# A change to a kernel

A Trainium2 kernel in Tile. Each change is traced through the code before it is run; then its result is given, and at the end why.

## The inputs

From the reference program:

~~~python
D_MODEL = 2048
BATCH = 1
SEQ = 256
DEPTH = 1
CTX_LEN = 256
GRID_W = 64
HEAD_DIM = D_MODEL // 16
N_HEADS_A = 8
N_KV_A = 2
GQA_GROUP = N_HEADS_A // N_KV_A
WINDOW = 128
BLOCK = 128
N_HEADS_B = 8
NB_ROWS = 8
NB_COLS = 16
D_FF = ((8 * D_MODEL // 3 + 255) // 256) * 256
CONV_W = 3
ROPE_BASE = 10000.0
EPS = 1e-6
NEG_INF = -1e30
W_QA = N_HEADS_A * HEAD_DIM
W_KA = N_KV_A * HEAD_DIM
W_B = N_HEADS_B * HEAD_DIM
SPLIT_WIDTHS = (W_QA, W_KA, W_KA, W_B, W_B, W_B, D_MODEL, D_MODEL)
SPLIT_POINTS = tuple(sum(SPLIT_WIDTHS[:i + 1]) for i in range(len(SPLIT_WIDTHS) - 1))
D_IN = sum(SPLIT_WIDTHS)
kernel_name = 'hybrid_dit_window_gqa_natten_convffn'
_drawn_inputs = setup_inputs
def setup_inputs(seed: int = 0) -> dict:
    key = jax.random.key(seed)
    ks = jax.random.split(key, 20)
    def nrm(k, shape, scale):
        return jax.random.normal(k, shape, jnp.float32) * scale
    def gain(k):
        return 1.0 + nrm(k, (DEPTH, D_MODEL), 0.05)
    return {
        'x': nrm(ks[0], (BATCH, SEQ, D_MODEL), 1.0),
        'c': nrm(ks[1], (BATCH, D_MODEL), 1.0),
        'ctx': nrm(ks[2], (BATCH, CTX_LEN, D_MODEL), 1.0),
        'c_ctx': nrm(ks[3], (D_MODEL,), 1.0),
        'w_mod': nrm(ks[4], (DEPTH, D_MODEL, 6 * D_MODEL), D_MODEL ** -0.5),
        'b_mod': nrm(ks[5], (DEPTH, 6 * D_MODEL), 0.01),
        'g_attn_pre': gain(ks[6]),
        'g_attn_post': gain(ks[7]),
        'g_ffn_pre': gain(ks[8]),
        'g_ffn_post': gain(ks[9]),
        'w_in': nrm(ks[10], (DEPTH, D_MODEL, D_IN), D_MODEL ** -0.5),
        'sink_a': nrm(ks[11], (DEPTH, N_HEADS_A), 1.0),
        'rpb_b': nrm(ks[12], (DEPTH, N_HEADS_B, 2 * NB_ROWS - 1, 2 * NB_COLS - 1), 0.5),
        'w_br_a': nrm(ks[13], (DEPTH, W_QA, D_MODEL), W_QA ** -0.5),
        'w_br_b': nrm(ks[14], (DEPTH, W_B, D_MODEL), W_B ** -0.5),
        'w_o': nrm(ks[15], (DEPTH, D_MODEL, D_MODEL), D_MODEL ** -0.5),
        'w_up': nrm(ks[16], (DEPTH, D_MODEL, 2 * D_FF), D_MODEL ** -0.5),
        'conv_w': nrm(ks[17], (DEPTH, CONV_W, 2 * D_FF), CONV_W ** -0.5),
        'conv_b': nrm(ks[18], (DEPTH, 2 * D_FF), 0.01),
        'w_down': nrm(ks[19], (DEPTH, D_FF, D_MODEL), D_FF ** -0.5),
    }
def setup_inputs(seed=0):
    import zlib
    import numpy as np
    out = dict(_drawn_inputs(seed))
    spreads = {}
    factors = {'b_mod': 2.933, 'sink_a': 8.0, 'conv_b': 8.0}
    for name, (base, spread) in spreads.items():
        noise = np.random.default_rng([zlib.crc32(name.encode()), seed]).standard_normal(out[name].shape)
        drawn = base * np.exp(spread * noise) if base else spread * noise
        out[name] = jnp.asarray(drawn.astype(out[name].dtype))
    for name, factor in factors.items():
        out[name] = (out[name] * factor).astype(out[name].dtype)
    return out
~~~

## The kernel

This version passes the check below. Parts that the changes do not touch are left out, as marked.

~~~python
from contextlib import ExitStack
import numpy as np
import concourse.bass as bass
import concourse.tile as tile
from concourse import mybir
from concourse._compat import with_exitstack
from concourse.masks import make_identity
F32 = mybir.dt.float32
F32R = mybir.dt.float32r
AF = mybir.ActivationFunctionType
ALU = mybir.AluOpType
P = 128
D = 2048
KT = D // P
S = 256
L = 256
T2 = S + L
HD = 128
NHA, NKVA, NHB = 8, 2, 8
GRP = NHA // NKVA
DFF = 5632
FT = DFF // P
NMOD = 96
EPS = 1e-6
NEG = -1e30
SCALE = HD ** -0.5
C_BMOD = 0
C_GPRE1 = 96
C_GPOST1 = 112
C_GPRE2 = 128
C_GPOST2 = 144
C_CW = 160
C_CB = C_CW + 3 * 2 * FT
C_SINK = C_CB + 2 * FT
NCOL = C_SINK + NHA
B_V = 0
B_Q = 10
B_BR = B_Q + 16
B_WO = B_BR + 48
B_UP = B_WO + 16
B_DN = B_UP + 88
NBLK = B_DN + 44
NK1 = 6
NK2 = NKVA + NHB - NK1
KW = (NKVA + NHB) * P
@with_exitstack
def layer_kernel(ctx, tc, xc, xt, ccol, crow, wm_sc, wm_sh, wm_b, cols, wk, ws, rope, rot, mask_a, bias_b, out):
    nc = tc.nc
    sync = nc.sync
    cp = ctx.enter_context(tc.tile_pool(name="cp", bufs=1))
    wp = ctx.enter_context(tc.tile_pool(name="wp", bufs=2))
    up = ctx.enter_context(tc.tile_pool(name="up", bufs=2))
    ps = ctx.enter_context(tc.tile_pool(name="ps", bufs=1, space=bass.MemoryType.PSUM))
    def acc(name):
        return ps.tile([P, 512], F32, tag="a", bufs=6, name=name)
    def bank(name):
        return ps.tile([P, 512], F32, tag="b", bufs=2, name=name)
    col = cp.tile([P, NCOL], F32, name="col")
    cc = cp.tile([P, KT, 32], F32, name="cc")
    ident = cp.tile([P, P], F32, name="ident")
    ones = cp.tile([P, P], F32, name="ones")
    modx = cp.tile([P, 64], F32, name="modx")
    gcol = cp.tile([P, 2, KT], F32, name="gcol")
    bgc = cp.tile([P, KT], F32, name="bgc")
    eps = cp.tile([P, 1], F32, name="eps")
    nc.gpsimd.memset(cc, 0.0)
    nc.gpsimd.memset(ones, 1.0)
    nc.gpsimd.memset(eps, EPS)
    make_identity(nc, ident)
# ... lines 70 to 80 stand in the diff
        return v
    def split(hi, lo, src):
        nc.scalar.activation(hi, src, AF.Copy)
        nc.vector.tensor_tensor(out=lo, in0=src, in1=hi, op=ALU.subtract)
    def halves(r):
        n = r.shape[-1]
        h = wp.tile([P, 2048], F32R, tag="wh", bufs=2, name=f"wh{nraw[0]}")
# ... lines 88 to 95 stand in the diff
            w = slice((k0 + i) * step + off, (k0 + i) * step + off + P)
            nc.tensor.matmul(pt[:, :], wh[:, w], a, start=first and i == 0, stop=False, skip_group_check=True)
            nc.tensor.matmul(pt[:, :S], wl[:, w], a[:, 0], start=False, stop=last and i == n - 1, skip_group_check=True)
    def add_halves(out_, pt, nm):
        t = up.tile([P, S], F32, tag="half", bufs=2, name=f"half_{nm}")
        nc.scalar.activation(t[:], pt[:, S:], AF.Copy)
        nc.vector.tensor_tensor(out=out_, in0=pt[:, :S], in1=t[:], op=ALU.add)
# ... lines 103 to 114 stand in the diff
        r = pool.tile([P, D], F32, tag="crb", bufs=1, name=f"crb{nmod[0]}")
        sync.dma_start(out=r, in_=crow.partition_broadcast(P))
        nc.scalar.activation(r[:], r[:], AF.Silu)
        return r
    def gain_row(i, j0, g0, dst):
        g = up.tile([P, KT], F32, tag="half", bufs=2, name=f"gr{i}")
        nc.vector.tensor_tensor(
            out=g[:], in0=modx[:, j0 : j0 + KT], in1=col[:, C_BMOD + 32 + j0 : C_BMOD + 32 + j0 + KT], op=ALU.add)
        nc.vector.tensor_tensor(out=g[:], in0=g[:], in1=col[:, g0 : g0 + KT], op=ALU.mult)
        pt = bank(f"ptg{i}")
        nc.tensor.transpose(pt[:KT, :P], g[:], ident[:])
        e = up.tile([P, P], F32, tag="half", bufs=2, name=f"ge{i}")
        nc.scalar.activation(e[:KT, :], pt[:KT, :P], AF.Copy)
        sync.dma_start(out=ggd[i], in_=e[:KT, :])
        sync.dma_start(out=dst, in_=ggd[i].rearrange("a b -> (a b)").partition_broadcast(P))
    zs = ExitStack()
    with ExitStack() as mx:
        hp = mx.enter_context(tc.tile_pool(name="hp", bufs=1))
        hx = hp.tile([P, KT, 2, S], F32R, name="hx")
# ... lines 134 to 147 stand in the diff
            kv = at.enter_context(ExitStack())
            hcp = kv.enter_context(tc.tile_pool(name="hcp", bufs=1))
            hc = hcp.tile([P, KT, 2, L], F32R, name="hc")
            shc = hcp.tile([P, KT, 32], F32, name="shc")
            hh = (hx, hc)
            st = kv.enter_context(ExitStack())
            sp = st.enter_context(tc.tile_pool(name="sp", bufs=1, side="right"))
            xn = sp.tile([P, KT, T2], F32, name="xn")
            ssq = sp.tile([P, T2], F32, name="ssq")
            rs = sp.tile([P, T2], F32, name="rs")
            Gc = sp.tile([P, KT, 2], F32, name="Gc")
            nc.gpsimd.memset(ssq, 0.0)
            nc.gpsimd.memset(shc, 0.0)
# ... lines 161 to 168 stand in the diff
                    nc.tensor.matmul(
                        pm[32 * j : 32 * j + 32, :P], cc[:, q, :], r[:, q * P : q * P + P], start=q < 4, stop=q >= KT - 4)
                ev = sp.tile([P, P], F32, tag="ev", bufs=2, name=f"ev{k}")
                nc.scalar.activation(ev[:], pm[:, :P], AF.Copy)
                pt = bank(f"ptm{k}")
                nc.tensor.transpose(pt[:, :P], ev[:], ident[:])
                red = sp.tile([P, 2], F32, tag="red", bufs=2, name=f"red{k}")
                nc.vector.tensor_reduce(
                    out=red[:], in_=pt[:, :P].rearrange("p (j w) -> p w j", j=4)[:, 0:2, :],
                    axis=mybir.AxisListType.X, op=ALU.add)
                nc.vector.tensor_scalar(
                    out=Gc[:, k, :], in0=red[:], scalar1=col[:, C_GPRE1 + k : C_GPRE1 + k + 1],
                    scalar2=bgc[:, k : k + 1], op0=ALU.mult, op1=ALU.add)
                hf = sp.tile([P, T2], F32, tag="hf", bufs=2, name=f"hg{k}")
                for v in range(2):
                    nc.vector.tensor_scalar(
                        out=hf[:, v * S : v * S + S], in0=xn[:, k, v * S : v * S + S], scalar1=Gc[:, k, v : v + 1],
                        scalar2=None, op0=ALU.mult)
                for v in range(2):
                    split(hh[v][:, k, 0], hh[v][:, k, 1], hf[:, v * S : v * S + S])
                sq = sp.tile([P, T2], F32, tag="sq", bufs=2, name=f"sq{k}")
                nc.scalar.activation(sq[:], xn[:, k], AF.Square)
                nc.gpsimd.tensor_tensor(out=ssq[:], in0=ssq[:], in1=sq[:], op=ALU.add)
            def keys(pk, wh, wl, o, k):
                w = slice(o, o + P)
                for a, wt in ((0, wh), (1, wh), (0, wl)):
                    for v in range(2):
                        nc.tensor.matmul(
# ... lines 197 to 211 stand in the diff
                    keys(pk[i], wh, wl, (k % 2) * NK1 * P + i * P, k)
            pss = bank("pss")
            nc.tensor.matmul(pss[:], ones[:], ssq[:], start=True, stop=True)
# ... lines 215 to 249 stand in the diff
                    h_ = hf[:, v * S : v * S + S]
                    nc.vector.tensor_scalar(
                        out=h_, in0=xn[:, k, v * S : v * S + S], scalar1=Gc[:, k, v : v + 1],
                        scalar2=shc[:, k, v : v + 1], op0=ALU.mult, op1=ALU.add)
                    split(hh[v][:, k, 0], hh[v][:, k, 1], h_)
            for i in range(NK2):
                nc.vector.tensor_tensor(out=kT[:, NK1 + i], in0=pk[i][:], in1=rs[:], op=ALU.mult)
# ... lines 257 to 263 stand in the diff
                for _ in range(n):
                    k = nkc[0]
                    nkc[0] += 1
                    r = raw_block(wk[k], (P, KW))
                    for j in range(4):
                        n_ = min(384, KW - 384 * j)
                        nc.tensor.matmul(
                            pc[32 * j : 32 * j + 32, :n_], shc[:, k, :], r[:, 384 * j : 384 * j + n_],
                            start=k == 0, stop=k == KT - 1)
            nb = 0
# ... lines 274 to 281 stand in the diff
                            src, t0 = hh[i // 2], (i % 2) * P
                            for q, (a, wt) in enumerate(((0, wh), (1, wh), (0, wl))):
# ... lines 284 to 303 stand in the diff
                            o_ = (i % 3) * P + 32 * (i // 3) + v
                            nc.vector.tensor_scalar(
                                out=kT[:, i, v * S : v * S + S], in0=kT[:, i, v * S : v * S + S],
                                scalar1=kb[:, o_ : o_ + 1], scalar2=None, op0=ALU.add)
# ... lines 308 to 313 stand in the diff
            mk = at2.tile([P, 2, T2], F32, bufs=1, name="mk")
            bb = [at2.tile([P, 2, T2], F32, bufs=1, name=f"bb{i}") for i in range(2)]
# ... lines 316 to 348 stand in the diff
                        scalar=col[:, C_SINK + hd : C_SINK + hd + 1] if is_a else -3.0e38, accum_out=m)
                    nc.vector.tensor_scalar(out=nm, in0=m, scalar1=-1.0, scalar2=None, op0=ALU.mult)
                    nc.scalar.activation(sm[:], sm[:], AF.Exp, bias=nm, accum_out=z)
                    if is_a:
                        nc.scalar.activation(ez, col[:, C_SINK + hd : C_SINK + hd + 1], AF.Exp, bias=nm)
# ... lines 354 to 393 stand in the diff
            split(zz[:, j, 0], zz[:, j, 1], sg[0][:])
        br.close()
    nc.vector.tensor_tensor(
        out=modx[:, 16:48], in0=modx[:, 16:48], in1=col[:, C_BMOD + 48 : C_BMOD + 80], op=ALU.add)
# ... lines 398 to 408 stand in the diff
                    for t in range(2):
                        for q, (a, wt) in enumerate(((0, wh), (1, wh), (0, wl))):
                            nc.tensor.matmul(
# ... lines 412 to 438 stand in the diff
            for t in range(2):
                cs = slice(c * 512, c * 512 + 512)
                nc.vector.scalar_tensor_tensor(
                    out=x1[:, t, cs], in0=yg[:, t, cs], scalar=r[:, 0, t : t + 1], in1=x1[:, t, cs],
# ... lines 443 to 448 stand in the diff
            nc.scalar.activation(yg[:, 0, cs], x1[:, 0, cs], AF.Copy, scale=r[:, 1, 0:1])
            nc.vector.tensor_scalar(
                out=yg[:, 1, cs], in0=x1[:, 1, cs], scalar1=r[:, 1, 1:2], scalar2=None, op0=ALU.mult)
            for b in range(2):
                pt = bank(f"ptx{c}_{b}")
                for f in range(2):
                    for t in range(2):
                        o_ = c * 512 + (2 * b + f) * P
                        nc.tensor.transpose(
                            pt[:, f * S + t * P : f * S + t * P + P], yg[:, t, o_ : o_ + P], ident[:])
                for f in range(2):
                    j = 4 * c + 2 * b + f
                    g_, s_ = gcol[:, 1, j : j + 1], modx[:, 16 + j : 17 + j]
                    nc.scalar.activation(h2[:, j, 0], pt[:, f * S : f * S + S], AF.Identity, scale=g_, bias=s_)
                    t_ = up.tile([P, S], F32, tag="half", bufs=2, name=f"h2t{j}")
                    nc.vector.tensor_scalar(
# ... lines 465 to 475 stand in the diff
            out=a[:, 1:], in0=u[:, : S - 1], scalar=cw[0], in1=a[:, 1:], op0=ALU.mult, op1=ALU.add)
        nc.vector.scalar_tensor_tensor(
            out=a[:, : S - 1], in0=u[:, 1:], scalar=cw[2], in1=a[:, : S - 1], op0=ALU.mult, op1=ALU.add)
        return a
    def gate(j, a, g):
        nc.scalar.activation(g[:], g[:], AF.Silu)
        nc.vector.tensor_tensor(out=a[:], in0=a[:], in1=g[:], op=ALU.mult)
# ... lines 483 to 489 stand in the diff
                mm2(pu[i], wh, wl, h2, kk, 1, k, k == 0, k == KT - 1, step=512, off=i * P)
    for j in range(2):
        a, g = (conv(pu[2 * j + i], j + i * FT, i) for i in range(2))
        gate(j, a, g)
# ... lines 494 to 512 stand in the diff
            cs = slice(c * 512, c * 512 + 512)
            nc.vector.scalar_tensor_tensor(
                out=x1[:, t, cs], in0=yg[:, t, cs], scalar=r[:, t : t + 1], in1=x1[:, t, cs],
                op0=ALU.mult, op1=ALU.add)
            (sync if t else nc.scalar).dma_start(out=out[:, t, cs], in_=x1[:, t, cs])
def _constants():
    half = HD // 2
    n = half // 2
    inv = (np.float32(10000.0) ** (-np.arange(n, dtype=np.float32) / np.float32(n))).astype(np.float32)
    t = np.arange(S)
    cos, sin = np.empty((HD, S), np.float32), np.empty((HD, S), np.float32)
    for a, pos in ((0, t // 64), (half, t % 64)):
        ang = inv[:, None] * pos.astype(np.float32)[None, :]
        for b, sgn in ((0, -1.0), (n, 1.0)):
            cos[a + b : a + b + n] = np.cos(ang)
            sin[a + b : a + b + n] = sgn * np.sin(ang)
    sc = np.float32(SCALE)
    rope = np.ascontiguousarray(np.stack([cos * sc, sin * sc, cos, sin], axis=1)).astype(np.float32)
    rot = np.zeros((HD, HD), np.float32)
    for a in (0, half):
        for i in range(n):
            rot[a + n + i, a + i] = 1.0
            rot[a + i, a + n + i] = 1.0
    q, k = np.arange(S)[:, None], np.arange(S)[None, :]
    m = np.where(np.abs(k - q) <= 128, 0.0, NEG).astype(np.float32)
    mask = np.zeros((P, 2, T2), np.float32)
    mask[:, :, :S] = m.reshape(2, P, S).transpose(1, 0, 2)
    qr, qc, kr, kc = q // 64, q % 64, k // 64, k % 64
    dr = kr - qr + 7
    dc = np.clip(kc - qc, -15, 15) + 15
    st = np.clip(qc - 8, 0, 48)
    ok = (kc >= st) & (kc < st + 16)
    return rope, rot, mask, dr, dc, ok
_INS = ["xc", "xt", "ccol", "crow", "wm_sc", "wm_sh", "wm_b", "cols", "wk", "ws", "rope", "rot", "mask_a", "bias_b"]
def _layout(x, c, ctx, c_ctx, w_mod, b_mod, g_attn_pre, g_attn_post, g_ffn_pre, g_ffn_post,
            w_in, sink_a, rpb_b, w_br_a, w_br_b, w_o, w_up, conv_w, conv_b, w_down):
    f = lambda a: np.asarray(a)
    x, ctx, w_mod, w_in = f(x)[0], f(ctx)[0], f(w_mod)[0], f(w_in)[0]
    rope, rot, mask, dr, dc, ok = _constants()
    def feat(a):
        return a.T.reshape(KT, P, -1).transpose(1, 0, 2)
    def cols_of(v):
        return v.reshape(-1, P).T
    def units(w):
        k, n = w.shape
        return w.reshape(k // P, P, n // P, P).transpose(2, 1, 0, 3)
    o = {}
    xf, cf = feat(x), feat(ctx)
    o["xc"] = np.concatenate([xf, cf], axis=2)
    o["xt"] = x.reshape(2, P, D).transpose(1, 0, 2)
    o["ccol"] = np.stack([cols_of(f(c)[0]), cols_of(f(c_ctx))], axis=2)
    o["crow"] = f(c)[0]
    o["wm_sh"] = w_mod[:, :2048].reshape(KT, P, D)
    o["wm_sc"] = units(w_mod[:, 2048:4096]).reshape(KT, P, D)
    o["wm_b"] = w_mod[:, 4096:].T.reshape(64, P, D)
    cw = f(conv_w)[0].reshape(3, 2 * FT, P).transpose(2, 1, 0).reshape(P, 3 * 2 * FT)
    o["cols"] = np.concatenate(
        [cols_of(f(b_mod)[0]), cols_of(f(g_attn_pre)[0]), cols_of(f(g_attn_post)[0]), cols_of(f(g_ffn_pre)[0]),
         cols_of(f(g_ffn_post)[0]), cw, cols_of(f(conv_b)[0]), np.broadcast_to(f(sink_a)[0][None, :], (P, NHA))],
        axis=1)
    ws = np.empty((NBLK, P, 2048), w_in.dtype)
    qa, ka, va, qb, kb, vb, ga, gb = np.split(w_in, np.cumsum([1024, 256, 256, 1024, 1024, 1024, 2048])[:7], axis=1)
    flat = lambda a: a.reshape(-1, P, 2048)
    o["wk"] = np.concatenate([kb, ka], axis=1).reshape(KT, P, KW)
    def slabs(w, n):
        k = 2048 // n
        return w.reshape(-1, k, P, w.shape[1] // n, n).transpose(3, 0, 2, 1, 4).reshape(-1, P, 2048)
    v = np.concatenate([va, vb], axis=1)
    ws[B_V : B_V + 8] = slabs(v[:, :1024], 512)
    ws[B_V + 8 : B_Q] = slabs(v[:, 1024:], 256)
    ws[B_Q : B_Q + 8] = flat(units(qa))
    ws[B_Q + 8 : B_BR] = flat(units(qb))
    br = ws[B_BR:B_WO].reshape(KT, 3, P, 2048)
    br[:, 0] = flat(units(ga))
    br[:, 1] = flat(units(gb))
    br[:, 2, :, :1024] = units(f(w_br_a)[0]).reshape(KT, P, 1024)
    br[:, 2, :, 1024:] = units(f(w_br_b)[0]).reshape(KT, P, 1024)
    ws[B_WO:B_UP] = slabs(f(w_o)[0], 512)
    wu = f(w_up)[0]
    first = np.concatenate([wu[:, i * P + q * DFF : i * P + q * DFF + P] for i in range(2) for q in range(2)], axis=1)
    ws[B_UP : B_UP + 4] = slabs(first, 512)
    u = flat(units(wu))
    ws[B_UP + 4 : B_DN : 2] = u[2:FT]
    ws[B_UP + 5 : B_DN : 2] = u[FT + 2 :]
    ws[B_DN:] = slabs(f(w_down)[0], 512)
    o["ws"] = ws
    o["rope"], o["rot"], o["mask_a"] = rope, rot, mask
    bias = np.where(ok[None], f(rpb_b)[0][:, dr, dc], np.float32(NEG)).astype(np.float32)
    o["bias_b"] = bias.reshape(NHB, 2, P, S).transpose(0, 2, 1, 3)
    return {k: np.ascontiguousarray(o[k]) for k in _INS}
def kernel(**inputs):
# ... lines 604 to 610 left out
    for name in _INS:
        a = laid[name]
        arrays[f"in_{name}_dram"] = a
        args.append(nc.dram_tensor(f"in_{name}_dram", a.shape, _mybir.dt.from_np(a.dtype), kind="ExternalInput").ap())
    args.append(nc.dram_tensor("out_0_dram", (P, 2, D), _mybir.dt.from_np(np.dtype("float32")), kind="ExternalOutput").ap())
# ... lines 616 to 619 left out
    return np.ascontiguousarray(got.transpose(1, 0, 2).reshape(1, S, D))
~~~

## The check

Each version is built for the chip and then run in the instruction-level simulator with its race detector on. The run must end, and the outputs must be finite and agree with the reference within bounds. A version can fail by a data race, a semaphore race, a deadlock, NaN or inf, wrong values, a read of memory that it has not written, or a refusal by the build. The simulator fills memory that was never written with NaN and refuses most reads of bytes that still belong to an earlier tile. Tile gives a tile its slot at its first write; tiles of one tag take their slots in the order in which the code first writes them, while other ready work may be reordered; a deadlock over slots is found when the kernel is built.

## Change 1, to the kernel above

~~~diff
--- before.py
+++ after.py
@@ -70,11 +70,13 @@
     sync.dma_start(out=cc[:, :, 0:2], in_=ccol)
     sync.dma_start(out=col, in_=cols)
     nc.scalar.activation(cc[:, :, 0:2], cc[:, :, 0:2], AF.Silu)
+    x1d = tc.dram_tile([P, 2, D], F32, name="x1d")
     ggd = tc.dram_tile([2, KT, P], F32, name="ggd")
     nraw = [0]
+    nmod = [0]
     def raw_block(src, shape=(P, 2048)):
         nraw[0] += 1
-        r = wp.tile([P, 2048], F32, tag="raw", bufs=3, name=f"raw{nraw[0]}")
+        r = wp.tile([P, 2048], F32, tag="raw", bufs=4, name=f"raw{nraw[0]}")
         n = int(np.prod(shape[1:]))
         v = r[:, :n]
         sync.dma_start(out=v if len(shape) == 2 else v.rearrange("p (a b) -> p a b", a=shape[1]), in_=src)
@@ -88,8 +90,25 @@
         lo = wp.tile([P, 2048], F32R, tag="wl", bufs=2, name=f"wl{nraw[0]}")
         split(h[:, :n], lo[:, :n], r)
         return h, lo
-    def block(i):
-        return halves(raw_block(ws[i]))
+    srcs = [(wk[2 * g : 2 * g + 2, :, : NK1 * P].rearrange("k p n -> p k n"), (P, 2, NK1 * P)) for g in range(8)]
+    srcs += [(wk[4 * g : 4 * g + 4, :, NK1 * P :].rearrange("k p n -> p k n"), (P, 4, NK2 * P)) for g in range(4)]
+    srcs += [(ws[i], (P, 2048)) for i in range(NBLK)]
+    raws, parts, nblk = {}, {}, [0]
+    def load_to(i):
+        for q in range(min(i, len(srcs) - 1) + 1):
+            if q not in raws:
+                raws[q] = raw_block(*srcs[q])
+    def split_to(i):
+        load_to(i)
+        for q in range(min(i, len(srcs) - 1) + 1):
+            if q not in parts:
+                parts[q] = halves(raws[q])
+    def block(ahead=2):
+        i = nblk[0]
+        nblk[0] += 1
+        split_to(i + 1)
+        load_to(i + ahead)
+        return parts[i]
     def mm2(pt, wh, wl, act, k0, n, kk0, first, last, step=P, off=0):
         for i in range(n):
             a = act[:, kk0 + i]
@@ -103,12 +122,19 @@
     def rstd_of(pt, dst):
         nc.scalar.activation(dst, pt, AF.Sqrt, scale=1.0 / D, bias=eps[:, 0:1])
         nc.vector.reciprocal(dst, dst)
-    nmod = [0]
-    def mods(n, row):
+    held = []
+    def load_mod():
+        if nmod[0] + len(held) < 64:
+            held.append(raw_block(wm_b[nmod[0] + len(held)]))
+    def mods(n, row, ahead=1):
         for _ in range(n):
+            if not held:
+                load_mod()
+            r = held.pop(0)
             j = nmod[0]
             nmod[0] += 1
-            r = raw_block(wm_b[j])
+            if ahead:
+                load_mod()
             nc.vector.scalar_tensor_tensor(
                 out=r, in0=r, scalar=1.0, in1=row, op0=ALU.mult, op1=ALU.mult, accum_out=modx[:, j : j + 1])
     def silu_row(pool):
@@ -134,14 +160,11 @@
         with ExitStack() as at:
             ap = at.enter_context(tc.tile_pool(name="ap", bufs=1, side="right"))
             kT = ap.tile([P, NKVA + NHB, T2], F32, name="kT")
-            rp = ap.tile([P, 4, S], F32, name="rp")
-            rt = ap.tile([P, P], F32, name="rt")
-            tmp = at.enter_context(tc.tile_pool(name="tmp", bufs=1, side="right"))
             def rope_into(dst, t, which, nm):
                 pr = acc(f"pr_{nm}")
                 nc.tensor.matmul(pr[:, :S], rt[:], t, start=True, stop=True)
-                a = tmp.tile([P, S], F32, tag="ra", name=f"ra_{nm}")
-                b = tmp.tile([P, S], F32, tag="rb", name=f"rb_{nm}")
+                a = vp.tile([P, S], F32, tag="ra", name=f"ra_{nm}")
+                b = vp.tile([P, S], F32, tag="rb", name=f"rb_{nm}")
                 nc.vector.tensor_tensor(out=a[:], in0=t, in1=rp[:, 2 * which], op=ALU.mult)
                 nc.vector.tensor_tensor(out=b[:], in0=pr[:, :S], in1=rp[:, 2 * which + 1], op=ALU.mult)
                 nc.vector.tensor_tensor(out=dst, in0=a[:], in1=b[:], op=ALU.add)
@@ -161,8 +184,12 @@
             nc.vector.scalar_tensor_tensor(
                 out=bgc[:], in0=col[:, C_BMOD + KT : C_BMOD + 2 * KT], scalar=1.0,
                 in1=col[:, C_GPRE1 : C_GPRE1 + KT], op0=ALU.add, op1=ALU.mult)
+            rsc = {}
+            def load_sc(k):
+                if k < KT:
+                    rsc[k] = raw_block(wm_sc[k])
             def scale_of(k):
-                r = raw_block(wm_sc[k])
+                r = rsc[k]
                 pm = bank(f"pm{k}")
                 for q in range(KT):
                     j = q % 4
@@ -197,15 +224,18 @@
                             pk[:, v * S : v * S + S], wt[:, w], hh[v][:, k, a],
                             start=k == 0 and a == 0 and wt is wh and v == 0, stop=k == KT - 1 and wt is wl,
                             skip_group_check=True)
+            load_sc(0)
             sync.dma_start(out=xn[:, 0:2], in_=xc[:, 0:2])
+            load_to(0)
+            load_sc(1)
             scale_of(0)
             pk = [acc(f"pk{i}") for i in range(NK1)]
             for k in range(KT):
+                if k % 2 == 0 and k + 2 < KT:
+                    sync.dma_start(out=xn[:, k + 2 : k + 4], in_=xc[:, k + 2 : k + 4])
+                load_sc(k + 2)
                 if k % 2 == 0:
-                    wh, wl = halves(raw_block(
-                        wk[k : k + 2, :, : NK1 * P].rearrange("k p n -> p k n"), (P, 2, NK1 * P)))
-                    if k + 2 < KT:
-                        sync.dma_start(out=xn[:, k + 2 : k + 4], in_=xc[:, k + 2 : k + 4])
+                    wh, wl = block(1)
                 if k + 1 < KT:
                     scale_of(k + 1)
                 for i in range(NK1):
@@ -215,35 +245,32 @@
             rstd_of(pss[:], rs[:])
             for i in range(NK1):
                 nc.vector.tensor_tensor(out=kT[:, i], in0=pk[i][:], in1=rs[:], op=ALU.mult)
-            sync.dma_start(out=rp, in_=rope)
-            sync.dma_start(out=rt, in_=rot)
             pm = bank("pmsh")
             pk = [acc(f"pk{NK1 + i}") for i in range(NK2)]
+            rsh = {k: raw_block(wm_sh[k]) for k in range(2)}
             for g in range(4):
+                wh, wl = block(1)
                 for k in range(4 * g, 4 * g + 4):
-                    r = raw_block(wm_sh[k])
+                    if k + 2 < KT:
+                        rsh[k + 2] = raw_block(wm_sh[k + 2])
                     for j in range(4):
                         nc.tensor.matmul(
-                            pm[32 * j : 32 * j + 32, :], cc[:, k, :], r[:, 512 * j : 512 * j + 512],
+                            pm[32 * j : 32 * j + 32, :], cc[:, k, :], rsh[k][:, 512 * j : 512 * j + 512],
                             start=k == 0, stop=k == KT - 1)
-                wh, wl = halves(raw_block(
-                    wk[4 * g : 4 * g + 4, :, NK1 * P :].rearrange("k p n -> p k n"), (P, 4, NK2 * P)))
-                if g == 3:
-                    ev = sp.tile([P, 512], F32, tag="hf", bufs=2, name="evsh")
-                    nc.scalar.activation(ev[:], pm[:], AF.Copy)
-                    pt = bank("ptsh")
-                    for b in range(4):
-                        nc.tensor.transpose(pt[:, b * P : b * P + P], ev[:, b * P : b * P + P], ident[:])
-                    view = pt[:].rearrange("p (b j w) -> p j b w", b=4, j=4, w=32)
-                    bm = col[:, C_BMOD : C_BMOD + KT].rearrange("p (j b) -> p j b", j=4)
-                    for v in range(2):
-                        nc.vector.tensor_tensor(
-                            out=shc[:].rearrange("p (j b) w -> p j b w", j=4)[:, :, :, v],
-                            in0=view[:, :, :, v], in1=bm, op=ALU.add)
-                for k in range(4 * g, 4 * g + 4):
                     nc.vector.tensor_tensor(out=xn[:, k], in0=xn[:, k], in1=rs[:], op=ALU.mult)
                     for i in range(NK2):
                         keys(pk[i], wh, wl, (k % 4) * NK2 * P + i * P, k)
+            ev = sp.tile([P, 512], F32, tag="hf", bufs=2, name="evsh")
+            nc.scalar.activation(ev[:], pm[:], AF.Copy)
+            pt = bank("ptsh")
+            for b in range(4):
+                nc.tensor.transpose(pt[:, b * P : b * P + P], ev[:, b * P : b * P + P], ident[:])
+            view = pt[:].rearrange("p (b j w) -> p j b w", b=4, j=4, w=32)
+            bm = col[:, C_BMOD : C_BMOD + KT].rearrange("p (j b) -> p j b", j=4)
+            for v in range(2):
+                nc.vector.tensor_tensor(
+                    out=shc[:].rearrange("p (j b) w -> p j b w", j=4)[:, :, :, v],
+                    in0=view[:, :, :, v], in1=bm, op=ALU.add)
             for k in range(KT):
                 hf = sp.tile([P, T2], F32, tag="hf", bufs=2, name=f"hf{k}")
                 for v in range(2):
@@ -257,7 +284,12 @@
             st.close()
             vp = at.enter_context(tc.tile_pool(name="vp", bufs=1, side="right"))
             vv = vp.tile([P, 4, 1280], F32, name="vv")
-            crb = silu_row(vp)
+            cbp = kv.enter_context(tc.tile_pool(name="cbp", bufs=1))
+            crb = silu_row(cbp)
+            rp = vp.tile([P, 4, S], F32, name="rp")
+            rt = vp.tile([P, P], F32, name="rt")
+            sync.dma_start(out=rp, in_=rope)
+            sync.dma_start(out=rt, in_=rot)
             pc = bank("pc")
             nkc = [0]
             def key_shift(n):
@@ -274,8 +306,11 @@
             for c, (n0, nw, per) in enumerate(((0, 512, 4), (512, 512, 4), (1024, 256, 8))):
                 pv = [acc(f"pv{c}_{i}") for i in range(4)]
                 for g in range(KT // per):
-                    wh, wl = block(B_V + (0, 4, 8)[c] + g)
+                    wh, wl = block(2)
                     for kk in range(per):
+                        if nb < 8 and kk % 2:
+                            key_shift(1)
+                            mods(1, crb[:])
                         k = g * per + kk
                         w = slice(kk * nw, kk * nw + nw)
                         for i in range(4):
@@ -284,20 +319,18 @@
                                 nc.tensor.matmul(
                                     pv[i][:, :nw], src[:, k, a, t0 : t0 + P], wt[:, w],
                                     start=k == 0 and q == 0, stop=k == KT - 1 and q == 2)
-                    key_shift(2 if nb < 8 else 0)
-                    mods(2 if nb < 8 else 1, crb[:])
                     nb += 1
                 for i in range(4):
                     nc.scalar.activation(vv[:, i, n0 : n0 + nw], pv[i][:, :nw], AF.Copy)
                 if c == 1:
-                    ev = vp.tile([P, 384], F32, tag="evk", name="evk")
+                    ev = cbp.tile([P, 384], F32, tag="evk", name="evk")
                     nc.gpsimd.memset(ev, 0.0)
                     nc.scalar.activation(ev[:, :P], pc[:, :P], AF.Copy)
                     nc.scalar.activation(ev[:96, P:], pc[:96, P:384], AF.Copy)
                     pt = bank("ptk")
                     for b in range(3):
                         nc.tensor.transpose(pt[:, b * P : b * P + P], ev[:, b * P : b * P + P], ident[:])
-                    kb = vp.tile([P, 384], F32, tag="kb", name="kb")
+                    kb = cbp.tile([P, 384], F32, tag="kb", name="kb")
                     nc.vector.tensor_copy(kb[:], pt[:, :384])
                     for i in range(NKVA + NHB):
                         for v in range(2):
@@ -308,6 +341,8 @@
                     for i in range(NKVA):
                         rope_into(kT[:, NHB + i, :S], kT[:, NHB + i, :S], 1, f"k{i}")
             kv.close()
+            gq = mx.enter_context(tc.tile_pool(name="gq", bufs=2))
+            sg0 = [gq.tile([P, S], F32, tag=f"g{i}", name=f"g0_{i}") for i in range(2)]
             op = mx.enter_context(tc.tile_pool(name="op", bufs=1))
             ob = op.tile([P, 2 * NHA, S], F32, name="ob")
             at2 = at.enter_context(tc.tile_pool(name="at2", bufs=2, side="right"))
@@ -316,33 +351,52 @@
             sync.dma_start(out=mk, in_=mask_a)
             for b in bb:
                 nc.gpsimd.memset(b[:, :, S:], 0.0)
-            for hd in range(NHA + NHB):
+            def gate_done(i):
+                def f(pg):
+                    add_halves(sg0[i][:], pg, f"g0_{i}")
+                    nc.scalar.activation(sg0[i][:], sg0[i][:], AF.Sigmoid)
+                return f
+            qs, ra = {}, {}
+            def q_done(hd):
+                def f(pq):
+                    qs[hd] = at2.tile([P, S], F32, tag="q", bufs=3, name=f"q{hd}")
+                    if hd < NHA:
+                        ra[hd] = at2.tile([P, S], F32, tag="rq", bufs=1, name=f"rq{hd}")
+                        add_halves(ra[hd][:], pq, f"q{hd}")
+                    else:
+                        t = up.tile([P, S], F32, tag="half", name=f"qb{hd}")
+                        nc.scalar.activation(t[:], pq[:, S:], AF.Copy, scale=SCALE)
+                        nc.vector.scalar_tensor_tensor(
+                            out=qs[hd][:], in0=pq[:, :S], scalar=SCALE, in1=t[:], op0=ALU.mult, op1=ALU.add)
+                return f
+            todo = [q_done(hd) for hd in range(NHA + NHB)] + [gate_done(0), gate_done(1)]
+            cur = []
+            def fill(half):
+                if half == 0:
+                    n = len(todo)
+                    if not n:
+                        return
+                    cur[:] = [block(3), acc(f"pq{n}"), todo.pop(0)]
+                if cur:
+                    (wh, wl), pq, done = cur
+                    mm2(pq, wh, wl, hx, 8 * half, 8, 8 * half, half == 0, half == 1)
+                    if half == 1:
+                        done(pq)
+                        cur.clear()
+            pTs, sms, zs_ = {}, {}, {}
+            def scores(hd):
                 is_a = hd < NHA
                 kvh = NHB + hd // GRP if is_a else hd - NHA
-                v0 = (hd // GRP) * P if is_a else 256 + (hd - NHA) * P
-                wh, wl = block(B_Q + hd)
-                mods(1 if hd < 14 else 0, crb[:])
-                pq = acc(f"pq{hd}")
-                mm2(pq, wh, wl, hx, 0, KT, 0, True, True)
-                qT = at2.tile([P, S], F32, tag="q", bufs=3, name=f"q{hd}")
                 if is_a:
-                    t = at2.tile([P, S], F32, tag="rq", bufs=1, name=f"rq{hd}")
-                    add_halves(t[:], pq, f"q{hd}")
-                    rope_into(qT[:], t[:], 0, f"q{hd}")
                     bias = mk
                 else:
-                    t = up.tile([P, S], F32, tag="half", name=f"qb{hd}")
-                    nc.scalar.activation(t[:], pq[:, S:], AF.Copy, scale=SCALE)
-                    nc.vector.scalar_tensor_tensor(
-                        out=qT[:], in0=pq[:, :S], scalar=SCALE, in1=t[:], op0=ALU.mult, op1=ALU.add)
                     bias = bb[hd % 2]
                     sync.dma_start(out=bias[:, :, :S], in_=bias_b[hd - NHA])
-                pT = at2.tile([P, 4, S], F32, tag="pT", bufs=2, name=f"pT{hd}")
                 st_ = at2.tile([P, 2, 4], F32, tag="st", bufs=3, name=f"st{hd}")
                 for qt in range(2):
                     s_ps = acc(f"s{hd}_{qt}")
-                    nc.tensor.matmul(s_ps[:], qT[:, qt * P : qt * P + P], kT[:, kvh], start=True, stop=True)
-                    sm = at2.tile([P, T2], F32, tag="sm", bufs=3, name=f"sm{hd}_{qt}")
+                    nc.tensor.matmul(s_ps[:], qs[hd][:, qt * P : qt * P + P], kT[:, kvh], start=True, stop=True)
+                    sm = sms[hd, qt] = at2.tile([P, T2], F32, tag="sm", bufs=3, name=f"sm{hd}_{qt}")
                     m, nm, z, ez = (st_[:, qt, i : i + 1] for i in range(4))
                     nc.vector.tensor_tensor_reduce(
                         out=sm[:], in0=s_ps[:], in1=bias[:, qt], op0=ALU.add, op1=ALU.max, scale=1.0,
@@ -354,40 +408,62 @@
                         nc.vector.tensor_tensor(out=z, in0=z, in1=ez, op=ALU.add)
                     nc.vector.reciprocal(z, z)
                     nc.vector.tensor_scalar(out=sm[:], in0=sm[:], scalar1=z, scalar2=None, op0=ALU.mult)
+            def transposes(hd):
+                pT = pTs[hd] = at2.tile([P, 4, S], F32, tag="pT", bufs=2, name=f"pT{hd}")
+                for qt in range(2):
                     pt = bank(f"pt{hd}_{qt}")
                     for b in range(4):
-                        nc.tensor.transpose(pt[:, b * P : b * P + P], sm[:, b * P : b * P + P], ident[:])
+                        nc.tensor.transpose(pt[:, b * P : b * P + P], sms[hd, qt][:, b * P : b * P + P], ident[:])
                     nc.scalar.activation(
                         pT[:, :, qt * P : qt * P + P], pt[:].rearrange("p (b q) -> p b q", b=4), AF.Copy)
+            def values(hd):
+                v0 = (hd // GRP) * P if hd < NHA else 256 + (hd - NHA) * P
                 po = acc(f"po{hd}")
                 for b in range(4):
-                    nc.tensor.matmul(po[:, :S], vv[:, b, v0 : v0 + P], pT[:, b], start=b == 0, stop=b == 3)
+                    nc.tensor.matmul(po[:, :S], vv[:, b, v0 : v0 + P], pTs[hd][:, b], start=b == 0, stop=b == 3)
                 nc.scalar.activation(ob[:, hd], po[:, :S], AF.Copy)
+            NH = NHA + NHB
+            for q in range(2):
+                fill(0)
+                fill(1)
+                if q == 0:
+                    rope_into(qs[0][:], ra[0][:], 0, "q0")
+            for hd in range(NH + 1):
+                if hd < NH:
+                    scores(hd)
+                fill(0)
+                if 0 < hd + 1 < NHA:
+                    rope_into(qs[hd + 1][:], ra[hd + 1][:], 0, f"q{hd + 1}")
+                if hd > 0:
+                    transposes(hd - 1)
+                fill(1)
+                if hd > 0:
+                    values(hd - 1)
         zp = zs.enter_context(tc.tile_pool(name="zp", bufs=1, side="right"))
         zz = zp.tile([P, KT, 2, S], F32R, name="zz")
         br = zs.enter_context(ExitStack())
         gp = br.enter_context(tc.tile_pool(name="gp", bufs=2, side="right"))
         crb = silu_row(gp)
         oab = gp.tile([P, 2 * NHA, 2, S], F32R, bufs=1, name="oab")
+        for hd in range(2 * NHA):
+            split(oab[:, hd, 0], oab[:, hd, 1], ob[:, hd])
         for j in range(KT):
-            sg = []
-            for i in range(2):
-                wh, wl = block(B_BR + 3 * j + i)
+            sg = sg0 if j == 0 else []
+            for i in range(2 if j else 0):
+                wh, wl = block()
                 pg = acc(f"pg{j}_{i}")
                 mm2(pg, wh, wl, hx, 0, KT, 0, True, True)
-                g = gp.tile([P, S], F32, tag=f"g{i}", name=f"g{j}_{i}")
+                g = gq.tile([P, S], F32, tag=f"g{i}", name=f"g{j}_{i}")
+                mods(1, crb[:])
                 add_halves(g[:], pg, f"g{j}_{i}")
                 nc.scalar.activation(g[:], g[:], AF.Sigmoid)
                 sg.append(g)
-                mods(1, crb[:])
-                if j == 0:
-                    for hd in range(8 * i, 8 * i + 8):
-                        split(oab[:, hd, 0], oab[:, hd, 1], ob[:, hd])
-            wh, wl = block(B_BR + 3 * j + 2)
+            wh, wl = block()
+            mods(1, crb[:])
             for i in range(2):
                 pb = acc(f"pb{j}_{i}")
                 mm2(pb, wh, wl, oab, i * 8, 8, i * 8, True, True)
-                t = gp.tile([P, S], F32, tag="bt", name=f"bt{j}_{i}")
+                t = gq.tile([P, S], F32, tag="bt", name=f"bt{j}_{i}")
                 add_halves(t[:], pb, f"b{j}_{i}")
                 nc.vector.tensor_tensor(out=sg[i][:], in0=sg[i][:], in1=t[:], op=ALU.mult)
             nc.vector.tensor_tensor(out=sg[0][:], in0=sg[0][:], in1=sg[1][:], op=ALU.add)
@@ -398,11 +474,11 @@
     nc.vector.scalar_tensor_tensor(
         out=gcol[:, 1, :], in0=modx[:, 32:48], scalar=1.0, in1=col[:, C_GPRE2 : C_GPRE2 + KT],
         op0=ALU.add, op1=ALU.mult)
-    def norm_gain(act, wbase, nk, yg, grow, ss, pool, nm):
+    def norm_gain(act, nk, yg, grow, ss, nm):
         for c in range(4):
             py = [acc(f"py_{nm}{c}_{t}") for t in range(2)]
             for g in range(nk // 4):
-                wh, wl = block(wbase + c * (nk // 4) + g)
+                wh, wl = block(3)
                 for kk in range(4):
                     k = 4 * g + kk
                     w = slice(kk * 512, kk * 512 + 512)
@@ -412,27 +488,25 @@
                                 py[t][:], act[:, k, a, t * P : t * P + P], wt[:, w],
                                 start=k == 0 and q == 0, stop=k == nk - 1 and q == 2)
             for t in range(2):
-                junk = pool.tile([P, 512], F32, tag="junk", bufs=2, name=f"jk_{nm}{c}_{t}")
-                nc.scalar.activation(junk[:], py[t][:], AF.Square, accum_out=ss[:, t, c : c + 1])
                 cs = slice(c * 512, c * 512 + 512)
+                nc.scalar.activation(yg[:, t, cs], py[t][:], AF.Square, accum_out=ss[:, t, c : c + 1])
                 nc.vector.tensor_tensor(out=yg[:, t, cs], in0=py[t][:], in1=grow[:, cs], op=ALU.mult)
     def rstd_tok(ss, r):
         nc.vector.tensor_reduce(out=r, in_=ss, axis=mybir.AxisListType.X, op=ALU.add)
         rstd_of(r, r)
-    xp = ctx.enter_context(tc.tile_pool(name="xp", bufs=1))
-    x1 = xp.tile([P, 2, D], F32, name="x1")
-    sync.dma_start(out=x1, in_=xt)
     hs = ctx.enter_context(ExitStack())
     h2p = hs.enter_context(tc.tile_pool(name="h2p", bufs=1))
     h2 = h2p.tile([P, KT, 2, S], F32R, name="h2")
     with ExitStack() as ys:
         yp = ys.enter_context(tc.tile_pool(name="yp", bufs=1))
+        x1 = yp.tile([P, 2, D], F32, name="x1")
+        sync.dma_start(out=x1, in_=xt)
         yg = yp.tile([P, 2, D], F32, name="yg")
         grow = yp.tile([P, D], F32, name="grow")
         ss = yp.tile([P, 2, 2, 4], F32, name="ss")
         r = yp.tile([P, 2, 2], F32, name="r")
         gain_row(0, 0, C_GPOST1, grow)
-        norm_gain(zz, B_WO, KT, yg, grow, ss[:, 0], yp, "o")
+        norm_gain(zz, KT, yg, grow, ss[:, 0], "o")
         zs.close()
         rstd_tok(ss[:, 0], r[:, 0])
         for c in range(4):
@@ -443,6 +517,7 @@
                     op0=ALU.mult, op1=ALU.add)
                 junk = yp.tile([P, 512], F32, tag="junk", bufs=2, name=f"jk1_{c}_{t}")
                 nc.scalar.activation(junk[:], x1[:, t, cs], AF.Square, accum_out=ss[:, 1, t, c : c + 1])
+        sync.dma_start(out=x1d, in_=x1)
         rstd_tok(ss[:, 1], r[:, 1])
         for c in range(4):
             cs = slice(c * 512, c * 512 + 512)
@@ -465,11 +540,12 @@
                         out=t_[:], in0=pt[:, f * S : f * S + S], scalar1=g_, scalar2=s_, op0=ALU.mult, op1=ALU.add)
                     nc.vector.tensor_tensor(out=h2[:, j, 1], in0=t_[:], in1=h2[:, j, 0], op=ALU.subtract)
     fp = ctx.enter_context(tc.tile_pool(name="fp", bufs=1, side="right"))
+    cv = hs.enter_context(tc.tile_pool(name="cv", bufs=2))
     ff = fp.tile([P, FT, 2, S], F32R, name="ff")
     def conv(pu, f, i):
-        u = up.tile([P, S], F32, tag="u", name=f"u{f}")
+        u = cv.tile([P, S], F32, tag="u", name=f"u{f}")
         add_halves(u[:], pu, f"u{f}")
-        a = up.tile([P, S], F32, tag=f"a{i}", name=f"a{f}")
+        a = cv.tile([P, S], F32, tag=f"a{i}", name=f"a{f}")
         cw = [col[:, C_CW + 3 * f + q : C_CW + 3 * f + q + 1] for q in range(3)]
         nc.scalar.activation(a[:], u[:], AF.Identity, scale=cw[1], bias=col[:, C_CB + f : C_CB + f + 1])
         nc.vector.scalar_tensor_tensor(
@@ -483,7 +559,7 @@
         split(ff[:, j, 0], ff[:, j, 1], a[:])
     pu = [acc(f"pu0_{i}") for i in range(4)]
     for g in range(4):
-        wh, wl = block(B_UP + g)
+        wh, wl = block(3)
         for kk in range(4):
             k = 4 * g + kk
             for i in range(4):
@@ -494,19 +570,21 @@
     for j in range(2, FT):
         uu = []
         for i in range(2):
-            wh, wl = block(B_UP + 2 * j + i)
+            wh, wl = block(3)
             pu = acc(f"pu{j}_{i}")
             mm2(pu, wh, wl, h2, 0, KT, 0, True, True)
             uu.append(conv(pu, j + i * FT, i))
         gate(j, *uu)
     hs.close()
     yp = ctx.enter_context(tc.tile_pool(name="yp2", bufs=1))
+    x1 = yp.tile([P, 2, D], F32, name="x1b")
+    sync.dma_start(out=x1, in_=x1d)
     yg = yp.tile([P, 2, D], F32, name="yg2")
     grow = yp.tile([P, D], F32, name="grow2")
     ss = yp.tile([P, 2, 4], F32, name="ss_2")
     r = yp.tile([P, 2], F32, name="r_2")
     gain_row(1, 48, C_GPOST2, grow)
-    norm_gain(ff, B_DN, FT, yg, grow, ss, yp, "d")
+    norm_gain(ff, FT, yg, grow, ss, "d")
     rstd_tok(ss[:], r[:])
     for c in range(4):
         for t in range(2):
~~~

### Trace

1. Hunks in order, without judgement.
- Setup: adds DRAM tile `x1d`, moves `nmod`, takes tag "raw" from 3 to 4 slots.
- Block stream: `srcs`, `load_to`, `split_to`, `block(ahead)`; tags "wh"/"wl" stay at 2 slots.
- `mods`: gains the prefetch list `held` and `load_mod`.
- `rope_into`: scratch moves from pool `tmp` to `vp`; `rp` and `rt` move to `vp`.
- First key pass: loads of `wm_sc` run ahead through `rsc`.
- Second key pass: `rsh` runs ahead; the shift transposes move after the g loop.
- V phase: `crb`, `evk` and `kb` move to left pool `cbp`; `mods` and `key_shift` run on odd `kk` of the first 8 blocks.
- Attention: split into `fill`, `scores`, `transposes`, `values`; its `mods` call is gone; two gates move here through `sg0` in pool `gq`.
- Branch phase: all `oab` splits come first; `mods` sits in the gate loop and once after the third block.
- `norm_gain`: squares go into `yg`. `x1` is spilled to `x1d` and reloaded. `conv` uses pool `cv`.

2. Does the block stream return the right weights? `srcs` holds 8 + 4 + 222 entries.
- The first pass calls `block(1)` at even k, indices 0..7. The second calls it for g = 0..3, indices 8..11.
- V takes 10 calls, which are `B_V`..9. Attention takes 18 items of `todo`: 16 queries, then `B_BR` and `B_BR+1`.
- The branch at j = 0 takes one block, `B_BR+2`. Each j from 1 to 15 takes three, which is 46 in all, ending at `B_BR+47`.
- `B_WO` takes 16, up takes 4 + 84, down takes 4·11 = 44. The order agrees.

3. Can the raw slots lock?
- Start: raw1 = sc0, raw2 = src0, raw3 = sc1, raw4 = sc2. raw5 = src1 takes the slot of raw1, whose reader `scale_of(0)` precedes it.
- k = 1: raw6 follows the split of raw2.
- A middle trip, k = 8: sc9, sc10 and src5 are live, three tiles.
- Second pass: rsh k, k+1, k+2 and at most one source.
- V: src i+2, the held mod and a key-shift block make three.
- Attention with `block(3)`: src i+2, i+3 and one mod held across the whole phase make three, leaving one slot that circulates. Slots come from a free pool, so the held tile does not stop the others. The last key-pass trips only lower these counts. No cycle.

4. Can "wh"/"wl" lock? Each call splits i+1 into the slot of i-1. The matmuls of i-1 precede the call, `fill(1)` before the next `fill(0)` included. That closes it.

5. Does tag "sm", 3 slots, lock? `scores(hd)` writes two tiles while two of hd-1 await `transposes(hd-1)`, which is later in the code.
- `sm(hd,1)` needs the slot of `sm(hd-1,0)`. Its transposes need only that tile, `ident` and a "b" bank, none of which depends on `sm(hd,1)`.
- Other ready work may be moved ahead, so the transposes can run while that vector instruction is held back. No dependency cycle forms.
- Tag "a": two `s_ps`, `pq`, `pr` and `po` make five of six.
- "q": at hd = 0, `qs[0]`, `qs[1]` and `qs[2]` are live; `qs[3]` waits only for `scores(0)`. "rq" with one slot: `ra[1]` is read by `rope_into` before `fill(1)` writes `ra[2]`.

6. Space, roughly, in KiB per partition.
- Attention: cp 5.5, wp 64, up 2, hx 32, gq 6, ob 16, kT 20, vp 26.5, at2 about 30, so about 202.
- Key pass: 137.6 on the left plus about 65.2 on the right, near 203.
- The second is close enough to add in bytes. Left: cp 2080+2048+512+512+256+128+64+4 = 5604; wp 65536; up 2048; hx 32768; hc 32768; shc 2048; sum 140772. Right: 20480+32768+2048+2048+128+1024+16+4096+4096 = 66704. Total 207476 bytes, against about 208 KiB. It fits, and small padding does not fill the difference.
- The attention total in bytes: 5604+65536+2048+32768+6144+16384 = 128484; right 20480+20480+4096+512+2048 = 47616, at2 4096+8192+3072+1024+8192+96+6144 = 30816; total 206916. It fits as well.

7. Are all columns of `modx` still written? They are written only by `accum_out=modx[:, j : j + 1]`, one per `mods` trip, j counted by `nmod`. No memset of `modx` stands in the setup.
- Before: V gives 8·2 + 2·1 = 18, attention 14, branch 16·2 = 32. The sum is 64.
- After, V: `if nb < 8 and kk % 2` fires at kk = 1, 3 in blocks 0..7, so 16. Blocks 8 and 9 give none.
- After, attention: none.
- After, branch: j = 0 has `range(2 if j else 0)` empty, so only the single call after `block()`, 1. Each j = 1..15 gives 2 + 1 = 3, so 45. Sum 46.
- Total 16 + 46 = 62. Columns 62 and 63 are not written.

8. Does some other call supply the last two? `held` ends with the tile for j = 62 loaded, but loading writes no `modx` column. No `mods` call follows `br.close()`: the output projection, the up blocks and the down phase contain none. `crb` belongs to `gp`, which closes there too. Nothing closes the gap.

9. Who reads the columns? `modx[:, 16:48]` and `gain_row(0, 0, ...)` read only written ones. `gain_row(1, 48, C_GPOST2, grow)` performs `in0=modx[:, j0 : j0 + KT]`, columns 48..63, so it reads 62 and 63. They would then pass through the transpose, `ggd` and `grow` into the output. `modx` lives in `cp`, opened first and never released, so no earlier tile left finite values there.

10. Remaining places.
- `x1d` is written from `x1` after the residual updates and reloaded as `x1b`; the DRAM tile's accesses are tracked.
- `yg` is overwritten by the product after the square, both full slices.
- `rp` and `rt` are loaded before `rope_into`. `shc` is complete before `key_shift`.
- The ACT square with `accum_out` reads PSUM and writes SBUF, which is legal.

11. Weighing. The block order, slots and space hold. The missing two `mods` trips are certain on every schedule. The forecast is a read of never-written bytes, `modx` columns 62 and 63, in `gain_row(1, ...)`; the NaN fill could make the same fault show as NaN.

Verdict before the run: it reads memory that it has not written, or goes out of bounds (chance of passing: 4 in 100).

### Result

The version read memory that it had not written, or went out of bounds.

~~~text
RuntimeError: Attempt to read data for sbuf tensor modx_71 (id: 10) accessed memory that's partially uninitialized
~~~

## Trying a fix

Steps 7 and 9 found it: `modx_71` in the message is `modx`, partially uninitialized because columns 62 and 63 are never written. A repair must supply two more `mods` trips; the branch loop's j = 0, which lost its gate trips, has `crb` still alive.

~~~diff
--- before.py
+++ after.py
@@ -460,5 +460,5 @@
                 sg.append(g)
             wh, wl = block()
-            mods(1, crb[:])
+            mods(1 if j else 3, crb[:])
             for i in range(2):
                 pb = acc(f"pb{j}_{i}")
~~~

The count becomes 16 in V plus 3·16 in the branch, which is 64, so every `modx` column is written before `br.close()`. No tile is added. At j = 0 the raw slots hold source 42, the current mod and the next one, three of four, and each mod's reader needs only `crb`, so no lock is expected. The remaining risk is a later fault that the read hid, in the spill of `x1` or the down phase. Chance of passing: 88 in 100.

The patched version passed the check.

The run confirms that the unwritten read is gone and the outputs agree; the patched version was not run on a chip. The patch cures: the two missing products are computed. Every j of the branch now takes three trips, and at j = 0 the three stand together. V blocks 8 and 9 could have held them. "No tile is added" is false: loads of `wm_b` rise from 63 to 64.

## Why change 1 failed

A column filled through `accum_out` has its first write only when its own trip runs, so the trips over all phases must reach the last column read; this rule comes from the code. Before, trips in V, attention and the branch reached it.

A chip would be harmed as well (not run). By the code, features 1792 to 2047 of the second post-norm gain would be built from whatever SBUF held there.

The trace in hindsight. The forecast was right. Step 7 decided it, step 8 excluded a later supply, and step 9 found the reader.

Step 6 is false in its rough figures: "137.6 on the left plus about 65.2". Its own bytes, 140772 and 66704, give 137.5 and 65.1. The byte total 207476 recounts correctly and the conclusion stands.

Step 5 is false where it counts `qs[2]` as live at hd = 0. For the first eight heads `q_done` only makes the tile; its first write, and so its slot, comes with `rope_into`, for `qs[2]` at hd = 1, after `scores(0)` and `scores(1)`. The conclusion on tag "q" stands.

Step 7 is false in saying that the columns are written only by `accum_out`: `out=modx[:, 16:48]` later rewrites columns 16 to 47 in place. That write reads the same columns first and does not reach 62 and 63, so the count stands.

The patched version, which differs only in the `mods` count, settles the doubts of steps 2 to 6 for the simulator: block order, slots of "raw", "wh" and "sm", and space. The argument for "sm" in step 5 leaned on scheduler freedom and had no scheduled instruction order behind it; step 3 argued from code order and the free pool.

To carry over. When a change moves calls that each fill the next column of a shared tile between loops, add up the calls over all phases, the special first trip included, and compare the total with the columns read later.
